# A change to a kernel

A Trainium2 kernel in raw Bass. Each change is traced through the code before it is run; then its result is given, and at the end why.

## The inputs

From the reference program:

~~~python
D_MODEL = 1024
BATCH = 1
SEQ = 256
DEPTH = 2
GRID_W = 64
CTX_LEN = 256
N_MIXERS = 4
Q_BLOCK = 128
CHUNK = 64
ROPE_THETA = 10000.0
NORM_EPS = 1e-6
N_MOD = 9
D_FF = 2816
DIFF_HEADS = 8
DIFF_HEAD_DIM = D_MODEL // DIFF_HEADS // 2
RET_HEADS = 4
RET_KEY_DIM = D_MODEL // RET_HEADS
RET_VAL_DIM = 2 * D_MODEL // RET_HEADS
HGRN_EXPAND = 128
HGRN_HEADS = D_MODEL // HGRN_EXPAND
HGRN_KEY_DIM = HGRN_EXPAND
HGRN_VAL_DIM = D_MODEL // HGRN_HEADS
GQA_HEAD_DIM = 128
GQA_Q_HEADS = D_MODEL // GQA_HEAD_DIM
GQA_KV_HEADS = 2
GQA_GROUP = GQA_Q_HEADS // GQA_KV_HEADS
kernel_name = "hybrid_interleaved_diffusion_trunk"
_drawn_inputs = setup_inputs
def setup_inputs(seed: int = 0) -> dict:
    key = jax.random.key(seed)
    ks = jax.random.split(key, 32)
    D, F = D_MODEL, D_FF
    cnt = [len(range(m, DEPTH, N_MIXERS)) for m in range(N_MIXERS)]
    nA, nB, nC, nD = cnt
    def nrm(i, shape, scale):
        return jax.random.normal(ks[i], shape, jnp.float32) * scale
    gqa_in = D + 2 * GQA_KV_HEADS * GQA_HEAD_DIM
    return {
        "x": nrm(0, (BATCH, SEQ, D), 1.0),
        "c": nrm(1, (BATCH, D), 1.0),
        "ctx": nrm(2, (BATCH, CTX_LEN, D), 1.0),
        "c_ctx": nrm(3, (D,), 1.0),
        "mod_w": nrm(4, (DEPTH, D, N_MOD * D), 0.5 * D ** -0.5),
        "mod_b": nrm(5, (DEPTH, N_MOD * D), 0.02),
        "ffn1_w13": nrm(6, (DEPTH, D, 2 * F), D ** -0.5),
        "ffn1_w2": nrm(7, (DEPTH, F, D), F ** -0.5),
        "ffn2_w13": nrm(8, (DEPTH, D, 2 * F), D ** -0.5),
        "ffn2_w2": nrm(9, (DEPTH, F, D), F ** -0.5),
        "diff_w_in": nrm(10, (nA, D, 3 * D), D ** -0.5),
        "diff_w_out": nrm(11, (nA, D, D), D ** -0.5),
        "diff_lambda": nrm(12, (nA, 4, DIFF_HEAD_DIM), 0.1),
        "diff_subln_g": 1.0 + nrm(13, (nA, 2 * DIFF_HEAD_DIM), 0.02),
        "ret_w_in": nrm(14, (nB, D, 6 * D), D ** -0.5),
        "ret_w_out": nrm(15, (nB, 2 * D, D), (2 * D) ** -0.5),
        "ret_decay_exp": 5.0 + jnp.arange(RET_HEADS, dtype=jnp.float32) + nrm(16, (nB, 2, RET_HEADS), 0.1),
        "hgrn_w_in": nrm(17, (nC, D, 5 * D), D ** -0.5),
        "hgrn_w_out": nrm(18, (nC, D, D), D ** -0.5),
        "hgrn_lb_logits": nrm(19, (DEPTH, D), 0.1),
        "hgrn_norm_g": 1.0 + nrm(20, (nC, HGRN_VAL_DIM), 0.02),
        "gqa_w_in": nrm(21, (nD, D, gqa_in), D ** -0.5),
        "gqa_w_out": nrm(22, (nD, D, D), D ** -0.5),
        "gqa_q_norm_g": 1.0 + nrm(23, (nD, GQA_HEAD_DIM), 0.02),
        "gqa_k_norm_g": 1.0 + nrm(24, (nD, GQA_HEAD_DIM), 0.02),
        "final_norm_g": 1.0 + nrm(25, (D,), 0.02),
    }
def setup_inputs(seed=0):
    import zlib
    import numpy as np
    out = dict(_drawn_inputs(seed))
    spreads = {}
    factors = {'diff_lambda': 3.766, 'diff_subln_g': 8.0, 'final_norm_g': 2.808}
    for name, (base, spread) in spreads.items():
        noise = np.random.default_rng([zlib.crc32(name.encode()), seed]).standard_normal(out[name].shape)
        drawn = base * np.exp(spread * noise) if base else spread * noise
        out[name] = __import__('jax').numpy.asarray(drawn.astype(out[name].dtype))
    for name, factor in factors.items():
        out[name] = (out[name] * factor).astype(out[name].dtype)
    return out
~~~

## The kernel

This version passes the check below. Parts that the changes do not touch are left out, as marked.

~~~python
from contextlib import ExitStack
import concourse.bass as bass
from concourse import mybir
import numpy as np
ALU = mybir.AluOpType
ACT = mybir.ActivationFunctionType
AX = mybir.AxisListType
F32 = mybir.dt.float32
F32R = mybir.dt.float32r
P = 128
D = 1024
DT = D // P
LAT = 256
CTX = 256
TOK = LAT + CTX
TT = TOK // P
F = 2816
FT = F // P
DEPTH = 2
# ... lines 20 to 23 left out
GRID_W = 64
THETA = 10000.0
CW = 256
W2_ROWS = (6, 5, 6, 5)
UP_PAIRS = F // CW
DH = 8
DD = 64
# ... lines 31 to 40 stand in the diff
UNITS = DEPTH * MODT // 2
START_UNITS = 2 * DT // 2
START_ROW_SHIFTS = ()
START_ROWS = [(part, d) for d in range(DT) for part in ("scale", "shift") if part == "scale" or d in START_ROW_SHIFTS]
START_MADE = [("shift", d) for d in range(DT) if d not in START_ROW_SHIFTS]
UNIT_STEPS = 4
PIECE = DT * CW // 2
UP_UNITS = 2 * UP_PAIRS - 1
G_STEPS = 18
def rope_rows(n_tokens, head_dim):
    nq = head_dim // 4
    t = np.arange(n_tokens, dtype=np.float32)
    row, col = np.floor(t / GRID_W).astype(np.float32), np.mod(t, GRID_W).astype(np.float32)
# ... lines 54 to 78 left out
def plan():
    phases = []
    at = dict(q=0, sa=0, sb=0, n=0, x=0, u=0, xh=0, nm=0, st=0, sq=0, fold=0, half=0, xp=0, unit=START_UNITS, fa=0)
    def add(kind, q=0, s=0, sa=0, sb=0, n=0, x=0, u=0, **kw):
# ... lines 83 to 96 left out
    for L in range(DEPTH):
        last = L == DEPTH - 1
# ... lines 99 to 119 left out
    for before, ph in zip(phases, phases[1:]):
# ... lines 121 to 126 left out
def row(t, i):
    if isinstance(i, int):
        return t[:, i, :]
    return t[:, bass.ds(i, 1), :].rearrange("p a b -> p (a b)")
def trunk(nc, tokens, columns, cond_rows, row_params, mod_start, mod_rows, f1_w13, f1_w2, f2_w13, f2_w2,
# ... lines 132 to 136 left out
    with ExitStack() as stack:
        def sb(name, shape, dt=F32, where=stack):
            return where.enter_context(nc.sbuf_tensor(name, shape, dt))
        def sem(name):
            return stack.enter_context(nc.semaphore(name))
        hT = sb("hT", [P, DT, TOK])
        xh = sb("xh", [P, DT, TOK], F32R)
        xl = sb("xl", [P, DT, TOK], F32R)
        raw = sb("raw", [P, 4, PIECE])
        cond_row = raw[:, 2:4, :]
        wh = sb("wh", [P, 2, 8, CW], F32R)
        wl = sb("wl", [P, 2, 8, CW], F32R)
        tmp = sb("tmp", [P, 5, TOK])
# ... lines 150 to 162 left out
        modw = sb("modw", [P, 2 * DT * P])
        modw_slot = modw[:].rearrange("p (s k) -> p s k", s=2)
        later, earlier, twice = (modw[:, n * 2 * LAT:(n + 1) * 2 * LAT].rearrange("p (k t) -> p k t", k=2)
                                 for n in range(3))
        ex_odd = modw[:].rearrange("p (b j t) -> p b j t", b=2, j=2)
        with ExitStack() as g:
            uh = sb("uh", [P, FT, TOK], F32R, where=g)
            ul = sb("ul", [P, FT, TOK], F32R, where=g)
        with ExitStack() as g:
# ... lines 172 to 177 stand in the diff
        extra_hi, extra_lo = (flat(uh[:, a:a + 4, :]).rearrange("p (k c) -> p k c", c=CW) for a in (4, 8))
        region = sb("region", [P, 2 * FT * TOK])
        taken = [0]
        def part(*shape, at=None):
            a = taken[0] if at is None else at
            n = int(np.prod(shape))
            taken[0] = a + n
            assert taken[0] <= 2 * FT * TOK
            names = "abcd"[:len(shape)]
            flat = region[:, a:a + n]
            if len(shape) == 1:
                return flat
            return flat.rearrange(f"p ({' '.join(names)}) -> p {' '.join(names)}",
                                  **{k: v for k, v in zip(names[1:], shape[1:])})
# ... lines 192 to 195 left out
        start_w = {tile: (part(DT, P) if tile in START_MADE else part(D))
                   for d in range(DT) for tile in (("shift", d), ("scale", d))}
        start_sq = [part(TOK) for _ in range(DT)]
        start_end = taken[0] - DT * TOK
# ... lines 200 to 202 left out
            return region[:, a:a + D], region[:, a + D:a + 2 * D]
        qk = part(2 * DH, TOK, at=0)
        vd = part(TT, D)
# ... lines 206 to 212 stand in the diff
        rroped = part(2, 2, LAT, at=taken[0] - TT * LAT)
        qr = part(DT, LAT)
        kr = part(DT, TOK)
        orawr = part(2 * D // P, LAT, at=taken[0] - DT * TOK)
        ylast = part(DT, LAT, at=0)
# ... lines 218 to 223 left out
        lam2, lam_e, neglam, subg = cols(2), cols(2), cols(1), cols(1)
# ... lines 225 to 230 left out
        pt = stack.enter_context(nc.psum_tensor("pt", [P, 8, TOK], F32))
        SUM, BC = 7, 6
        raw_landed = [sem(f"raw_landed{n}") for n in range(4)]
        hi_ready = sem("hi_ready")
        lo_ready = sem("lo_ready")
        chunk_done = sem("chunk_done")
        first_tile_done = [sem("first_tile_done0"), sem("first_tile_done1")]
        half_done, sq_folded = sem("half_done"), sem("sq_folded")
        evac = [sem("evac0"), sem("evac1")]
# ... lines 240 to 262 left out
        rope_landed, swapped, rope_terms, roped = (sem("rope_landed"), sem("swapped"), sem("rope_terms"),
                                                   sem("roped"))
# ... lines 265 to 268 left out
        pv_done, o_squared = sem("pv_done"), sem("o_squared")
        hvar_ready, hrstd_ready = sem("hvar_ready"), sem("hrstd_ready")
        o_scaled, o_turned, o_hi = sem("o_scaled"), sem("o_turned"), sem("o_hi")
# ... lines 272 to 328 left out
        def _(sp):
# ... lines 330 to 366 left out
            for ph in phases:
# ... lines 368 to 381 left out
                elif kind in ("diff_qk", "diff_v", "ret_q", "ret_k", "ret_mix", "ret_gate"):
                    w, col0, count = {"diff_qk": (diff_w_in, 0, 4), "diff_v": (diff_w_in, 2 * D, 2),
# ... lines 384 to 411 left out
        def _(pool):
# ... lines 413 to 421 left out
            def add(ph, e, T):
# ... lines 423 to 425 left out
                nc.gpsimd.tensor_tensor(ssq[:, 0:T], ssq[:, 0:T], tmp[:, e % 2, 0:T], ALU.add).then_inc(sq_added, 1)
            for ph in phases:
# ... lines 428 to 436 left out
                if ph.get("units"):
# ... lines 438 to 444 left out
                    if kind == "up" and ph["L"] == 0 and ph["f"] == 2:
                        pool.wait_ge(probs_turned, V)
                    if u0 == START_UNITS:
                        pool.wait_ge(lo_ready, 4)
                    for e in range(2):
                        fetch(u0, e, u0 // (MODT // 2))
                    for L in range(DEPTH):
                        a = max(u0 + 1, L * MODT // 2)
                        b = min(u0 + ph["units"], (L + 1) * MODT // 2)
                        if a < b:
                            with pool.Fori(a, b) as u:
# ... lines 456 to 465 stand in the diff
                if kind == "down":
                    clear(ph)
                    for e in range(POOLED):
                        add(ph, e, ph["T"])
                elif kind == "diff_attn":
                    for h in range(DH):
                        pool.wait_ge(hvar_ready, h + 1)
                        cut = slice(TT * h, TT * (h + 1))
                        nc.gpsimd.tensor_tensor(hrstd[:, cut], hvar[:, cut], nhalf.to_broadcast([P, TT]), ALU.pow).then_inc(hrstd_ready, 1)
# ... lines 475 to 485 left out
        def _(act):
# ... lines 487 to 489 left out
            def split(pair, s, rows=DT, late=False, pieces=(0, 1)):
                act.wait_ge(chunk_done, 2 * pair + s - 1)
                for p in pieces:
                    part_rows, k0 = halves_of(rows)[p], p * halves_of(rows)[0]
                    slot = raw_slot(late, s, p)
                    act.wait_ge(raw_landed[slot], 16 * raw_count(late, pair, s))
                    nc.scalar.copy(flat(wh[:, s, k0:k0 + part_rows]), raw[:, slot, 0:part_rows * CW]).then_inc(hi_ready, 1)
            def tile_done(set_use, s, t, n):
                if t == 0:
                    act.wait_ge(first_tile_done[s], set_use + 1)
                else:
                    act.wait_ge(chunk_done, n + 1)
            def square(d, cut):
                nc.scalar.activation(tmp[:, d % 2, cut], hT[:, d, cut], ACT.Square).then_inc(sq_ready, 1)
            def half_squares(ph, half):
                before = ph["before"]
                for t in range(2):
                    act.wait_ge(evac[half], 2 * (before[("sa", "sb")[half]] + 2 - half) + t + 1)
                    act.wait_ge(sq_added, (1 + POOLED) * (ph["n"] - 1) + POOLED + t)
                    square(POOLED + t, slice(half * LAT, (half + 1) * LAT))
            def copy_out(ph, dst, T, i, s, factor=1.0):
                for t in range(2):
                    tile_done((ph["sa"], ph["sb"])[s] + i, s, t, 2 * (ph["q"] + i) + s)
                    nc.scalar.activation(row(dst, 4 * i + 2 * s + t)[:, 0:T], pt[:, 2 * s + t, 0:T], ACT.Copy,
                                         scale=factor).then_inc(evac[s], 1)
                split(ph["q"] + i + 1, s, late=is_late(ph))
            def exps(u, b):
                nk = TOK if u % 2 == 0 else CTX
                act.wait_ge(shifted, 2 * u + b + 1)
                if u >= 2:
                    act.wait_ge(probs_turned, 2 * (u - 2) + b + 1)
                for j in range(2):
                    nc.scalar.activation(ex(u, b)[:, j, 0:nk], pt[:, 2 * b + j, 0:nk], ACT.Exp,
                                         bias=shift[:, 2 * b + j:2 * b + j + 1],
                                         accum_out=masses(u, b)[:, j:j + 1]).then_inc(exped, 1)
# ... lines 525 to 531 left out
            def decay_exps(h):
                act.wait_ge(dec_sum, h + 1)
                nc.scalar.activation(dec[:, h % 2, 0:2], dec[:, h % 2, 0:2], ACT.Exp).then_inc(dec_exp, 1)
                for k in range(2):
                    nc.scalar.activation(dec[:, h % 2, 2 + k], gap, ACT.Exp, scale=lgam[:, h:h + 1],
                                         bias=bias_f[:, 2 * h + k:2 * h + k + 1]).then_inc(dec_exp, 1)
                    nc.scalar.activation(tmp[:, 2 + h % 2, k * LAT:(k + 1) * LAT], gap, ACT.Exp,
                                         scale=nlgam[:, RH + h:RH + h + 1],
# ... lines 540 to 560 left out
            for n_ph, ph in enumerate(phases):
# ... lines 562 to 613 left out
                elif kind == "up":
# ... lines 615 to 618 left out
                    def pair(i):
# ... lines 620 to 632 left out
                        for t in range(2):
                            if T == LAT:
                                act.wait_ge(u_made, 2 * i + t + 1)
                            else:
                                act.wait_ge(evac[1], 2 * (s0[1] + i) + t + 1)
                            nc.scalar.copy(row(uh, 2 * i + t)[:, 0:T], tmp[:, 2 + t, 0:T]).then_inc(u_hi_done, 1)
# ... lines 639 to 642 left out
                elif kind == "down":
                    nc_, n = len(ph["rows"]), ph["n"]
                    for m in range(4 * nc_):
                        j, e = divmod(m, nc_)
                        if e == nc_ - 1 and not (ph["split"] and j == 3):
                            for t in range(2):
                                act.wait_ge(evac[j % 2], 2 * (s0[j % 2] + j // 2) + t + 1)
# ... lines 650 to 653 left out
                elif kind in ("diff_qk", "ret_q", "ret_k"):
                    dst, T = {"diff_qk": (qk, TOK), "ret_q": (qr, LAT), "ret_k": (kr, TOK)}[kind]
# ... lines 656 to 672 left out
                    if kind == "diff_qk":
                        with act.Fori(0, 2) as i:
                            for s in range(2):
                                copy_out(ph, dst, T, i, s, factor=DD ** -0.5)
                    with act.Fori(2, 4) as i:
# ... lines 678 to 698 stand in the diff
                        act.wait_ge(probs_turned, 2 * u + b + 1)
                        if u >= 2:
# ... lines 701 to 727 stand in the diff
                        nc.scalar.copy(yhl[:, 2 * b:2 * b + 2, 0:LAT],
                                       pt[:, b, :].rearrange("p (d t) -> p d t", d=2)).then_inc(y_hi, 1)
                    def square_r(h):
# ... lines 731 to 733 left out
                        nc.scalar.activation(tmp[:, 0:2, :].rearrange("p a c -> p (a c)"),
                                             orawr[:, 4 * h:4 * h + 4, :].rearrange("p a c -> p (a c)"),
                                             ACT.Square).then_inc(rsquared, 1)
                    act.wait_ge(roped, 2 * 2 * DH)
# ... lines 738 to 747 left out
                elif kind == "ret_gate":
                    def gate_pair(i):
                        for s in range(2):
                            for t in range(2):
                                tile_done(s0[s] + i, s, t, 2 * (q0 + i) + s)
                                nc.scalar.activation(tmp[:, t, 0:LAT], pt[:, 2 * s + t, 0:LAT], ACT.Silu).then_inc(evac[s], 1)
                            split(q0 + i + 1, s, late=late)
                            for t in range(2):
                                act.wait_ge(gated, 4 * i + 2 * s + t + 1)
                                nc.scalar.copy(row(oh, 4 * i + 2 * s + t), tmp[:, 2 + t, 0:LAT]).then_inc(gate_hi, 1)
# ... lines 758 to 762 left out
        def _(dve):
# ... lines 764 to 766 left out
            def rest(chunk, s, rows=DT, late=False, pieces=(0, 1)):
                for p in pieces:
                    part_rows, k0 = halves_of(rows)[p], p * halves_of(rows)[0]
                    cut = slice(k0, k0 + part_rows)
                    dve.wait_ge(hi_ready, 2 * chunk + p + 1)
                    nc.vector.tensor_tensor(flat(wl[:, s, cut]), raw[:, raw_slot(late, s, p), 0:part_rows * CW],
                                            flat(wh[:, s, cut].bitcast(F32)), ALU.subtract).then_inc(lo_ready, 1)
# ... lines 774 to 781 left out
            def tile_done(set_use, s, t, n):
                if t == 0:
                    dve.wait_ge(first_tile_done[s], set_use + 1)
                else:
                    dve.wait_ge(chunk_done, n + 1)
# ... lines 787 to 815 left out
                        dve.wait_ge(first_tile_done[half], before[("sa", "sb")[half]] + 3 - half)
# ... lines 817 to 926 left out
            for n_ph, ph in enumerate(phases):
# ... lines 928 to 1083 left out
                elif kind == "down":
                    nc_ = len(ph["rows"])
                    dve.wait_ge(gate_ready, ph["n"])
                    for m in range(4 * nc_):
                        j, e = divmod(m, nc_)
                        g = j % 2
                        if e == nc_ - 1 and not (ph["split"] and j == 3):
                            for t in range(2):
# ... lines 1092 to 1103 left out
                                ins.then_inc(evac[g], 1)
# ... lines 1105 to 1119 left out
                elif kind == "ret_k":
                    before = ph["before"]
                    dve.wait_ge(rope_landed, 32)
                    for h in range(RH):
                        dve.wait_ge(evac[h % 2], 2 * ((before["sa"], before["sb"])[h % 2] + h // 2 + 1))
# ... lines 1125 to 1128 left out
                    for i in range(2):
                        for s in range(2):
                            h = 2 * i + s
                            rest(2 * (q0 + i + 1) + s, s, late=late)
# ... lines 1133 to 1135 left out
                            dve.wait_ge(evac[s], 2 * (s0[s] + i + 1))
                            rope_pair(RH + h, h % 2, kr[:, 2 * h:2 * h + 2, 0:LAT])
                            if h == 2:
# ... lines 1139 to 1166 stand in the diff
                        dve.wait_ge(scored, 2 * u + b + 1)
                        nc.vector.tensor_reduce(shift[:, 2 * b:2 * b + 2], pt[:, 2 * b:2 * b + 2, 0:nk], AX.X, ALU.max,
                                                negate=True).then_inc(shifted, 1)
                    def ratios(u):
# ... lines 1171 to 1176 left out
                        nc.vector.scalar_tensor_tensor(ratio[:, 0:2], m[:, 0:4:2], neglam, ratio[:, 2:4], ALU.mult,
                                                       ALU.mult).then_inc(ratio_ready, 1)
                        dve.wait_ge(ratio_ready, 2 * u + 2)
                    def mix(u, b):
                        nk = TOK if u % 2 == 0 else CTX
                        e = ex(u, b)
                        nc.vector.scalar_tensor_tensor(e[:, 0, 0:nk], e[:, 1, 0:nk], ratio[:, b:b + 1],
                                                       e[:, 0, 0:nk], ALU.mult, ALU.add).then_inc(mixed, 1)
                    def square_masses(h):
                        if h >= 2:
                            dve.wait_ge(hvar_ready, h - 1)
                        m0 = mass[:, 8 * (h % 2):8 * (h % 2) + 8:2]
# ... lines 1189 to 1194 stand in the diff
                        dve.wait_ge(mass_squared, h + 1)
                        nc.vector.scalar_tensor_tensor(hvar[:, TT * h:TT * (h + 1)], o_sums[:, TT * (h % 2):TT * (h % 2 + 1)], 1.0 / P,
                                                       mass_eps[:, TT * (h % 2):TT * (h % 2 + 1)], ALU.mult,
                                                       ALU.add).then_inc(hvar_ready, 1)
                    def scale_o(h):
                        dve.wait_ge(hrstd_ready, h + 1)
                        if h >= 2:
# ... lines 1202 to 1212 stand in the diff
                            if v % 2:
                                ratios(v // 2)
                                mix(v // 2, 0)
                            if v % 4 == 3:
# ... lines 1217 to 1224 stand in the diff
                        if v + 2 < V:
                            row_max(v // 2 + 1, v % 2)
                elif kind == "ret_mix":
# ... lines 1228 to 1231 left out
                    def sum_halves(h, s):
                        tiles = orawr[:, 4 * h + 2 * s:4 * h + 2 * s + 2, :]
                        halves = pt[:, 4 + 2 * s:6 + 2 * s, :].rearrange("p b (j t) -> p b j t", j=2)
                        dve.wait_ge(chunk_done, 2 * (q0 + h) + s + 1)
# ... lines 1236 to 1238 left out
                    def fold_r(h):
                        dve.wait_ge(rsquared, h + 1)
                        nc.vector.tensor_tensor(tmp[:, 0, :], tmp[:, 0, :], tmp[:, 1, :], ALU.add).then_inc(rfolded, 1)
                        if h < RH - 1:
                            dve.wait_ge(rfolded, 2 * h + 1)
                            nc.vector.tensor_tensor(qr[:, 2 * h, :], tmp[:, 0, 0:LAT], tmp[:, 0, LAT:], ALU.add).then_inc(rfolded, 1)
# ... lines 1245 to 1262 left out
                    mean(hvar[:, 0:2 * RH], pt[:, SUM, 0:2 * RH], RV).then_inc(rvar, 1)
# ... lines 1264 to 1289 left out
        def _(pe):
# ... lines 1291 to 1297 left out
            def products(chunk, s, out_set, use, nk, hi, lo, T, start, stop, between=None, by_row=None, weights=None):
                w_hi, w_lo = weights or (wh[:, s], wl[:, s])
                def one(t, k, parts):
                    a, b = start and k == 0, stop and k == nk - 1
                    cut = slice(t * P, (t + 1) * P)
                    bank = pt[:, 2 * out_set + t, 0:T]
# ... lines 1304 to 1338 left out
                else:
                    for k in range(nk):
                        a = one(0, k, ("hi", "lo"))
                    if stop:
                        a.then_inc(first_tile_done[out_set], 1)
# ... lines 1344 to 1347 left out
                b.then_inc(chunk_done, 1)
            def claim(s, set_use, t):
                if not (isinstance(set_use, int) and set_use == 0):
                    pe.wait_ge(evac[s], 2 * set_use - 1 + t)
            def piece(chunk, k):
                for p, row0 in enumerate((0, halves_of(DT)[0])):
                    if k == row0:
                        pe.wait_ge(lo_ready, 2 * chunk + p + 1)
# ... lines 1356 to 1362 left out
            def start_products(d):
                halves = TOK // LAT
                for s in range(2):
                    pe.wait_ge(lo_ready, 2 * (d // (DT // 2)) + s + 1)
                    if s == 0:
                        pe.wait_ge(x_hi_done, halves * (d + 1))
                    for t in range(2):
                        cut, bank = slice(t * P, (t + 1) * P), pt[:, 2 * s + t, :]
                        nc.tensor.matmul(bank, wh[:, s, d, cut], xh[:, d, :], start=(d == 0), stop=False)
                        nc.tensor.matmul(bank, wl[:, s, d, cut], xh[:, d, :], start=False, stop=False)
                pe.wait_ge(x_ready, d + 1)
                for s in range(2):
                    for t in range(2):
                        cut, bank = slice(t * P, (t + 1) * P), pt[:, 2 * s + t, :]
                        ins = nc.tensor.matmul(bank, wh[:, s, d, cut], xl[:, d, :], start=False, stop=(d == DT - 1))
                        if d == DT - 1:
                            ins.then_inc((first_tile_done[s], chunk_done)[t], 1)
# ... lines 1380 to 1385 stand in the diff
                    half = slice(j * DD, (j + 1) * DD)
                    ins = nc.tensor.matmul(pt[:, 2 * b + j, 0:nk],
# ... lines 1388 to 1393 stand in the diff
                if h:
                    pe.wait_ge(x_ready, head_x + h)
                for b in range(TT):
                    cut = slice(b * P, (b + 1) * P)
                    ins = nc.tensor.transpose(pt[:, SUM, cut], tmp[:, 2 + h % 2, cut], ident)
                ins.then_inc(o_turned, 1)
            def x_tiles(T):
                return (lambda k: xh[:, k, 0:T]), (lambda k: xl[:, k, 0:T])
# ... lines 1402 to 1429 left out
            def score_r(h):
                b0 = 0 if h else 4
                pe.wait_ge(roped, 2 * DH + 2 * RH + 2 * (h + 1))
# ... lines 1433 to 1468 left out
            def linear_pair(ph, i, T, beside=(), extra=False):
                hi, lo = x_tiles(T)
                if ph["kind"] == "up" and T == LAT:
                    hi, lo = (lambda k: xh[:, k, :]), None
# ... lines 1473 to 1564 left out
            for ph in phases:
                kind, q0, s0, T = ph["kind"], ph["q"], (ph["sa"], ph["sb"]), ph.get("T")
# ... lines 1567 to 1576 left out
                elif kind in ("diff_qk", "ret_q", "ret_gate"):
                    count, T = {"diff_qk": (4, TOK), "ret_q": (2, LAT), "ret_gate": (4, LAT)}[kind]
# ... lines 1579 to 1583 left out
                        linear_pair(ph, 0, T, [lambda: [sum_r(h) for h in range(RH)], spread_r])
                    with pe.Fori(1, count) as i:
                        linear_pair(ph, i, T)
# ... lines 1587 to 1613 stand in the diff
                        pe.wait_ge(mixed, 2 * u + b + 1)
                        if u or b:
                            pe.wait_ge(probs_ready, 2 * u + b)
# ... lines 1617 to 1644 stand in the diff
                    hi, lo = x_tiles(TOK)
                    pe.wait_ge(x_even, ph["xp"])
                    pe.wait_ge(x_odd, ph["xp"])
                    for i in range(2):
                        for s in range(2):
                            products(2 * (q0 + i) + s, s, s, s0[s] + i, DT, hi, lo, TOK, True, True)
# ... lines 1651 to 1664 left out
                elif kind == "down":
                    nc_, x0, u0 = len(ph["rows"]), ph["x"], ph["u"]
                    if ph["f"] and T == LAT:
                        hi, lo = (lambda k: uh[:, k, :]), None
# ... lines 1669 to 1675 stand in the diff
                    for m in range((3 if ph["split"] else 4) * nc_):
                        j, e = divmod(m, nc_)
                        k0, rows_, g = first_row(ph, e), ph["rows"][e], j % 2
                        by_row = None
                        h_, l_ = (lambda k, k0=k0: hi(k0 + k)), (lo and (lambda k, k0=k0: lo(k0 + k)))
# ... lines 1681 to 1691 left out
                    if ph["split"]:
# ... lines 1693 to 1697 left out
                        for i, (m, e, half) in enumerate(passes):
                            cut = slice(half * LAT, (half + 1) * LAT)
                            first, final = half not in halves[:i], half not in halves[i + 1:]
                            fresh = all(m != before for before, _, _ in passes[:i])
                            spent = all(m != after for after, _, _ in passes[i + 1:])
                            for t in range(2):
                                if first:
                                    claim(half, s0[half] + 2 - half, t)
                                bank = pt[:, 2 * half + t, 0:LAT]
# ... lines 1707 to 1730 left out
def laid_out(inputs):
    a = {name: np.asarray(v) for name, v in inputs.items()}
    both = np.concatenate([a["x"][0], a["ctx"][0]])
    cond = np.stack([a["c"][0], a["c_ctx"]])
    ret_cols = np.concatenate([np.arange(2 * D).reshape(-1, RK)[:, rope_order()].reshape(-1), np.arange(2 * D, a["ret_w_in"].shape[2])])
    first = a["mod_w"][0][:, 0:D].reshape(DT, P, DT, P)
# ... lines 1737 to 1763 left out
~~~

## The check

Each version is built for the chip and then run in the instruction-level simulator with its race detector on. The run must end, and the outputs must be finite and agree with the reference within bounds. A version can fail by a data race, a semaphore race, a deadlock, NaN or inf, wrong values, a read of memory that it has not written, or a refusal by the build. The simulator fills memory that was never written with NaN and refuses most reads of bytes that still belong to an earlier tile.

## Change 1, to the kernel above

~~~diff
--- before.py
+++ after.py
@@ -31,10 +31,18 @@
 LAM_INIT = 0.8 - 0.6 * float(np.exp(np.float64(0.0)))
 V = 4 * DH
 TURN_LAG = 4
-AT_SQUARE, AT_HI = TURN_LAG + 5, TURN_LAG + 10
-AT_MEAN, AT_SCALE, AT_LO = TURN_LAG + 6, TURN_LAG + 7, TURN_LAG + 10
-AT_TURN = TURN_LAG + 10
+AT_VALUES = (TURN_LAG + 3, TURN_LAG + 4)
+AT_SQUARES, AT_HI = (TURN_LAG + 4, TURN_LAG + 5), TURN_LAG + 9
+AT_MEAN, AT_SCALE, AT_LO = TURN_LAG + 5, TURN_LAG + 6, TURN_LAG + 9
+AT_TURN = TURN_LAG + 9
 V_STEPS = 4 * (DH - 1) + AT_HI + 1
+FILL = 2 * DT
+FILL_STEPS = ((1, (4, 4, 4, 4)), (6, (2,) * 8), (15, (3, 2, 2, 2, 2, 2, 3)), (23, (3, 2, 2, 2, 2, 2, 3)))
+AT_FILLED = {5: 0, 14: 1, 22: 2, 30: 3}
+AT_SPLIT, AT_REST = {4: (-1, 1), 15: (0, 0), 32: (0, 1)}, {4: (-1, 1), 16: (0, 0), 33: (0, 1)}
+ROPE_ORDER = [r for h in range(DH) for r in (h, DH + h)]
+ROPES_FIRST = 8
+AT_ROPE = {6 + 2 * n: ROPES_FIRST + 2 + n for n in range(6)}
 RH = 4
 RK = 256
 RV = 512
@@ -172,6 +180,8 @@
             ohl = sb("ohl", [P, 2 * D // P, TOK], F32R, where=g)
             oh, ol = ohl[:, :, 0:LAT], ohl[:, :, LAT:TOK]
         with ExitStack() as g:
+            head_out = sb("head_out", [P, 2 * DH, TOK], F32R, where=g)
+        with ExitStack() as g:
             xn = sb("xn", [P, 2, TT, D], F32R, where=g)
             aTr = sb("aTr", [P, 2, TT, LAT], F32R, where=g)
             yhl = sb("yhl", [P, DT, TOK], F32R, where=g)
@@ -206,7 +216,7 @@
         ex_even = part(2, 2, TOK)
         aTd = part(2, TT, LAT)
         droped = part(2, LAT)
-        other_rows = part(2 * DH, LAT, at=taken[0] - 2 * LAT - 2 * TT * LAT - 4 * TOK)
+        other_rows = part(2 * DH, LAT)
         xs_at = 2 * TT * D + 2 * TT * LAT
         xs = part(DT, TOK, at=xs_at)
         dec = part(2, TT, LAT)
@@ -456,10 +466,10 @@
                                 for e in range(2):
                                     fetch(u, e, L)
                 if kind == "diff_v":
-                    for s in range(2):
-                        pool.wait_ge(evac[s], 2 * (ph["sa"], ph["sb"])[s])
                     n = DD // 4
                     for g in range(4):
+                        for s in range(2):
+                            pool.wait_ge(evac[s], 2 * ((ph["sa"], ph["sb"])[s] - 3 + g))
                         for b in range(P // n):
                             pool.dma_start(other_rows[b * n:(b + 1) * n, 4 * g:4 * g + 4, :],
                                            qk[(b ^ 1) * n:((b ^ 1) + 1) * n, 4 * g:4 * g + 4, 0:LAT]).then_inc(swap_landed[g], 16)
@@ -678,21 +688,17 @@
                         for s in range(2):
                             copy_out(ph, dst, T, i, s)
                 elif kind == "diff_v":
-                    dst, count = vd, 2
                     act.wait_ge(lam_step, 2)
                     nc.scalar.activation(lam_e, lam2, ACT.Exp).then_inc(lam_exp, 1)
-                    def values_out(i, last=False):
-                        for s in range(2):
-                            for b in range(2):
-                                tile_done(s0[s] + i, s, b, 2 * (q0 + i) + s)
-                                nc.scalar.copy(dst[:, 2 * b:2 * b + 2, bass.ds((2 * i + s) * CW, CW)],
-                                               pt[:, 2 * s + b, :].rearrange("p (a c) -> p a c", a=2)).then_inc(evac[s], 1)
-                                if last and s == 1 and b == 0:
-                                    exps(0, 0)
-                            if not (last and s == 1):
-                                split(q0 + i + 1, s, late=late)
-                    for i in range(count):
-                        values_out(i, last=(i == count - 1))
+                    for s in range(2):
+                        for b in range(2):
+                            tile_done(s0[s], s, b, 2 * q0 + s)
+                            nc.scalar.copy(vd[:, 2 * b:2 * b + 2, s * CW:(s + 1) * CW],
+                                           pt[:, 2 * s + b, :].rearrange("p (a c) -> p a c", a=2)).then_inc(evac[s], 1)
+                            if s == 1 and b == 0:
+                                exps(0, 0)
+                        if s == 0:
+                            split(q0 + 1, 0, late=late)
                 elif kind == "diff_attn":
                     def turn_out(u, b):
                         k0, nt = (0, TT) if u % 2 == 0 else (TT // 2, TT // 2)
@@ -701,27 +707,39 @@
                             act.wait_ge(pv_done, u - 1)
                         nc.scalar.copy(aTd[:, u % 2, k0:k0 + nt, b * P:(b + 1) * P],
                                        pt[:, 4, k0 * P:(k0 + nt) * P].rearrange("p (k c) -> p k c", k=nt)).then_inc(probs_ready, 1)
-                    def square_o(h):
-                        act.wait_ge(pv_done, 2 * h + 2)
-                        if h >= 2:
+                    values = ph["before"]
+                    def filled(f):
+                        s, b = divmod(f, 2)
+                        tile_done((values["sa"], values["sb"])[s] + 1, s, b, 2 * (values["q"] + 1) + s)
+                        nc.scalar.copy(vd[:, 2 * b:2 * b + 2, (2 + s) * CW:(3 + s) * CW],
+                                       pt[:, 6, :].rearrange("p (a c) -> p a c", a=2)).then_inc(evac[s], 1)
+                    def squares_o(h, g):
+                        act.wait_ge(pv_done, 2 * h + g + 1)
+                        if h >= 2 and g == 0:
                             act.wait_ge(hvar_ready, h - 1)
-                        for b in range(TT):
+                        for b in range(2 * g, 2 * g + 2):
                             at = TT * (h % 2) + b
-                            nc.scalar.activation(tmp[:, 0, b * P:(b + 1) * P], pt[:, 5 + h % 2, b * P:(b + 1) * P], ACT.Square,
+                            nc.scalar.activation(tmp[:, 0, b * P:(b + 1) * P], pt[:, 5, b * P:(b + 1) * P], ACT.Square,
                                                  accum_out=o_sums[:, at:at + 1]).then_inc(o_squared, 1)
                     def hi_o(h):
                         act.wait_ge(o_turned, h + 1)
-                        nc.scalar.activation(xh[:, h, :], pt[:, SUM, :], ACT.Copy, scale=subg).then_inc(o_hi, 1)
+                        nc.scalar.activation(head_out[:, h, :], pt[:, SUM, :], ACT.Copy, scale=subg).then_inc(o_hi, 1)
                     for v in range(V_STEPS):
+                        if AT_SQUARES[1] <= v < AT_SQUARES[1] + 4 * DH and (v - AT_SQUARES[1]) % 4 == 0:
+                            squares_o((v - AT_SQUARES[1]) // 4, 1)
                         if TURN_LAG <= v < V + TURN_LAG:
                             turn_out((v - TURN_LAG) // 2, (v - TURN_LAG) % 2)
                         if 0 < v < V:
                             exps(v // 2, v % 2)
-                        if v == 4:
-                            split(q0, 1, late=late)
-                        for at, step in ((AT_SQUARE, square_o), (AT_HI, hi_o)):
-                            if at <= v < at + 4 * DH and (v - at) % 4 == 0:
-                                step((v - at) // 4)
+                        if v in AT_FILLED:
+                            filled(AT_FILLED[v])
+                        if v in AT_SPLIT:
+                            pair, s = AT_SPLIT[v]
+                            split(q0 + pair, s, late=late)
+                        if AT_SQUARES[0] <= v < AT_SQUARES[0] + 4 * DH and (v - AT_SQUARES[0]) % 4 == 0:
+                            squares_o((v - AT_SQUARES[0]) // 4, 0)
+                        if AT_HI <= v < AT_HI + 4 * DH and (v - AT_HI) % 4 == 0:
+                            hi_o((v - AT_HI) // 4)
                 elif kind == "ret_mix":
                     def rows_hi(h, b):
                         act.wait_ge(y_made, 4 * h + b + 1)
@@ -1139,28 +1157,27 @@
                                 probs(0)
                     decays(1)
                 elif kind == "diff_v":
-                    count = 2
                     dve.wait_ge(lam_exp, 1)
                     nc.vector.tensor_tensor(neglam, lam_e[:, 1:2], lam_e[:, 0:1], ALU.subtract).then_inc(lam_step, 1)
                     dve.wait_ge(lam_step, 3)
                     nc.vector.tensor_scalar(neglam, neglam, -LAM_INIT, None, ALU.add).then_inc(lam_step, 1)
                     nc.vector.tensor_scalar(subg, gcols[:, DT:DT + 1], 1.0 - LAM_INIT, None, ALU.mult).then_inc(lam_step, 1)
                     dve.wait_ge(lam_step, 5)
-                    def rope(r, bank, tile):
+                    def rope(n):
+                        r = ROPE_ORDER[n]
+                        tile, other = qk[:, r, 0:LAT], tmp[:, (1, 4)[n % 2], 0:LAT]
                         dve.wait_ge(swap_landed[r // 4], 16 * P * 4 // DD)
-                        nc.vector.tensor_tensor(tmp[:, bank % 2, 0:LAT], other_rows[:, r, :], droped[:, 1], ALU.mult).then_inc(rope_terms, 1)
+                        nc.vector.tensor_tensor(other, other_rows[:, r, :], droped[:, 1], ALU.mult).then_inc(rope_terms, 1)
                         nc.vector.tensor_tensor(tile, tile, droped[:, 0], ALU.mult).then_inc(rope_terms, 1)
-                        dve.wait_ge(rope_terms, 2 * r + 2)
-                        nc.vector.tensor_tensor(tile, tile, tmp[:, bank % 2, 0:LAT], ALU.add).then_inc(roped, 1)
+                        dve.wait_ge(rope_terms, 2 * n + 2)
+                        nc.vector.tensor_tensor(tile, tile, other, ALU.add).then_inc(roped, 1)
                     dve.wait_ge(rope_landed, 16)
                     for s in range(2):
                         dve.wait_ge(evac[s], 2 * s0[s])
-                    for i in range(count):
-                        for s in range(2):
-                            for e in range(4):
-                                rope(8 * i + 4 * s + e, 4 + e, row(qk, 8 * i + 4 * s + e)[:, 0:LAT])
-                            if not (i == count - 1 and s == 1):
-                                rest(2 * (q0 + i + 1) + s, s, late=late)
+                    for n in range(ROPES_FIRST):
+                        if n == ROPES_FIRST - 2:
+                            rest(2 * (q0 + 1), 0, late=late)
+                        rope(n)
                 elif kind == "diff_attn":
                     def row_max(u, b):
                         nk = TOK if u % 2 == 0 else CTX
@@ -1189,6 +1206,8 @@
                         nc.vector.scalar_tensor_tensor(mass_eps[:, TT * (h % 2):TT * (h % 2 + 1)], m0, EPS, m0, ALU.mult,
                                                        ALU.mult).then_inc(mass_squared, 1)
                     row_max(0, 0)
+                    rope(ROPES_FIRST)
+                    rope(ROPES_FIRST + 1)
                     row_max(0, 1)
                     def mean_o(h):
                         dve.wait_ge(o_squared, TT * (h + 1))
@@ -1202,11 +1221,11 @@
                             dve.wait_ge(o_turned, h - 1)
                         factors = hrstd[:, TT * h:TT * (h + 1)].rearrange("p (b o) -> p b o", o=1).broadcast_to([P, TT, P])
                         nc.vector.tensor_tensor(tmp[:, 2 + h % 2, :].rearrange("p (b d) -> p b d", b=TT),
-                                                pt[:, 5 + h % 2, :].rearrange("p (b d) -> p b d", b=TT), factors,
+                                                pt[:, 5, :].rearrange("p (b d) -> p b d", b=TT), factors,
                                                 ALU.mult).then_inc(o_scaled, 1)
                     def lo_o(h):
                         dve.wait_ge(o_hi, h + 1)
-                        nc.vector.scalar_tensor_tensor(xl[:, h, :], pt[:, SUM, :], subg, xh[:, h, :].bitcast(F32),
+                        nc.vector.scalar_tensor_tensor(head_out[:, DH + h, :], pt[:, SUM, :], subg, head_out[:, h, :].bitcast(F32),
                                                        ALU.mult, ALU.subtract).then_inc(x_ready, 1)
                     for v in range(V_STEPS):
                         if v < V:
@@ -1217,8 +1236,11 @@
                                 square_masses(v // 4)
                         if v % 2 == 0 and 0 < v <= V:
                             mix(v // 2 - 1, 1)
-                        if v == 4:
-                            rest(2 * q0 + 1, 1)
+                        if v in AT_REST:
+                            pair, s = AT_REST[v]
+                            rest(2 * (q0 + pair) + s, s, late=late)
+                        if v in AT_ROPE:
+                            rope(AT_ROPE[v])
                         for at, step in ((AT_MEAN, mean_o), (AT_SCALE, scale_o), (AT_LO, lo_o)):
                             if at <= v < at + 4 * DH and (v - at) % 4 == 0:
                                 step((v - at) // 4)
@@ -1380,6 +1402,8 @@
             def score(u, b):
                 h, g = u // 2, u % 2
                 nk, k0 = (TOK, 0) if g == 0 else (CTX, LAT)
+                if g == 0 and b == 0:
+                    pe.wait_ge(roped, 2 * (h + 1))
                 if u:
                     pe.wait_ge(exped, 4 * (u - 1) + 2 * b + 2)
                 for j in range(2):
@@ -1388,6 +1412,11 @@
                                            qk[half, h, g * LAT + b * P:g * LAT + (b + 1) * P],
                                            qk[half, DH + h, k0:k0 + nk], start=True, stop=True)
                 ins.then_inc(scored, 1)
+            def value_products(at, s, n, k):
+                cut = slice(n * P, (n + 1) * P)
+                nc.tensor.matmul(at, xh[:, k, cut], wh[:, s, k, :], start=(k == 0), stop=False)
+                nc.tensor.matmul(at, xh[:, k, cut], wl[:, s, k, :], start=False, stop=False)
+                return nc.tensor.matmul(at, xl[:, k, cut], wh[:, s, k, :], start=False, stop=(k == DT - 1))
             head_x = next(ph["x"] for ph in phases if ph["kind"] == "diff_attn")
             def turn_head(h):
                 pe.wait_ge(o_scaled, h + 1)
@@ -1587,27 +1616,19 @@
                     if kind == "diff_qk":
                         pe.wait_ge(unit_step, UNIT_STEPS * (ph["unit"] + ph["units"] - START_UNITS))
                 elif kind == "diff_v":
-                    count = 2
-                    def natural_pair(i, last=False):
-                        for s in range(2):
-                            pe.wait_ge(lo_ready, 2 * (2 * (q0 + i) + s + 1))
-                            claim(s, s0[s] + i, 1)
-                            for n in range(TT):
-                                at = pt[:, 2 * s + n // 2, (n % 2) * CW:(n % 2 + 1) * CW]
-                                cut = slice(n * P, (n + 1) * P)
-                                for k in range(DT):
-                                    nc.tensor.matmul(at, xh[:, k, cut], wh[:, s, k, :], start=(k == 0), stop=False)
-                                    nc.tensor.matmul(at, xh[:, k, cut], wl[:, s, k, :], start=False, stop=False)
-                                    ins = nc.tensor.matmul(at, xl[:, k, cut], wh[:, s, k, :], start=False, stop=(k == DT - 1))
-                                if n == 1:
-                                    ins.then_inc(first_tile_done[s], 1)
-                                if n == 1 and s == 1 and last:
-                                    pe.wait_ge(evac[0], 2 * (s0[0] + count))
-                                    pe.wait_ge(roped, DH + 1)
-                                    score(0, 0)
-                            ins.then_inc(chunk_done, 1)
-                    natural_pair(0)
-                    natural_pair(1, last=True)
+                    for s in range(2):
+                        pe.wait_ge(lo_ready, 2 * (2 * q0 + s + 1))
+                        claim(s, s0[s], 1)
+                        for n in range(TT):
+                            at = pt[:, 2 * s + n // 2, (n % 2) * CW:(n % 2 + 1) * CW]
+                            for k in range(DT):
+                                ins = value_products(at, s, n, k)
+                            if n == 1:
+                                ins.then_inc(first_tile_done[s], 1)
+                            if n == 1 and s == 1:
+                                pe.wait_ge(evac[0], 2 * (s0[0] + 1))
+                                score(0, 0)
+                        ins.then_inc(chunk_done, 1)
                 elif kind == "diff_attn":
                     def turn_probs(u, b):
                         k0 = 0 if u % 2 == 0 else TT // 2
@@ -1617,28 +1638,49 @@
                         for k in range(k0, TT):
                             ins = turn(pt[:, 4, k * P:(k + 1) * P], ex(u, b)[:, 0, (k - k0) * P:(k - k0 + 1) * P])
                         ins.then_inc(probs_turned, 1)
+                    before = ph["before"]
+                    def fill(f, a, b):
+                        s, half = divmod(f, 2)
+                        if a == 0:
+                            if half == 0:
+                                pe.wait_ge(lo_ready, 2 * (2 * (before["q"] + 1) + s + 1))
+                            if f:
+                                was, t = divmod(f - 1, 2)
+                                pe.wait_ge(evac[was], 2 * ((before["sa"], before["sb"])[was] + 1) + t + 1)
+                        for i in range(a, b):
+                            n, k = 2 * half + i // DT, i % DT
+                            ins = value_products(pt[:, 6, (n % 2) * CW:(n % 2 + 1) * CW], s, n, k)
+                        if b == FILL:
+                            ins.then_inc((first_tile_done[s], chunk_done)[half], 1)
+                    def fills(v):
+                        for f, (first, counts) in enumerate(FILL_STEPS):
+                            if first <= v < first + len(counts):
+                                a = sum(counts[:v - first])
+                                fill(f, a, a + counts[v - first])
                     def values(u):
                         h, g = u // 2, u % 2
                         k0 = 0 if g == 0 else TT // 2
                         pe.wait_ge(probs_ready, 2 * u + 2)
-                        if g == 0 and h >= 2:
-                            pe.wait_ge(o_scaled, h - 1)
+                        if g == 0 and h:
+                            pe.wait_ge(o_scaled, h)
+                        if g == 0 and h in (4, 6):
+                            pe.wait_ge(evac[h // 2 - 2], 2 * ((before["sa"], before["sb"])[h // 2 - 2] + 2))
                         for b in range(LAT // P):
                             at = g * LAT + b * P
                             for k in range(k0, TT):
-                                ins = nc.tensor.matmul(pt[:, 5 + h % 2, at:at + P], aTd[:, u % 2, k, b * P:(b + 1) * P],
+                                ins = nc.tensor.matmul(pt[:, 5, at:at + P], aTd[:, u % 2, k, b * P:(b + 1) * P],
                                                        vd[:, k, h * P:(h + 1) * P], start=(k == k0), stop=(k == TT - 1))
                         ins.then_inc(pv_done, 1)
-                    for s in range(2):
-                        pe.wait_ge(evac[s], 2 * s0[s])
-                    pe.wait_ge(roped, 16)
+                    pe.wait_ge(evac[1], 2 * (before["sb"] + 1))
                     for v in range(V_STEPS):
                         if 0 < v < V:
                             score(v // 2, v % 2)
+                        fills(v)
                         if TURN_LAG <= v < V + TURN_LAG:
                             turn_probs((v - TURN_LAG) // 2, (v - TURN_LAG) % 2)
-                        if TURN_LAG + 2 <= v < V + TURN_LAG + 2 and (v - TURN_LAG) % 2 == 0:
-                            values((v - TURN_LAG) // 2 - 1)
+                        for g in range(2):
+                            if AT_VALUES[g] <= v < AT_VALUES[g] + 4 * DH and (v - AT_VALUES[g]) % 4 == 0:
+                                values(2 * ((v - AT_VALUES[g]) // 4) + g)
                         if AT_TURN <= v < AT_TURN + 4 * (DH - 2) and (v - AT_TURN) % 4 == 0:
                             turn_head((v - AT_TURN) // 4)
                 elif kind == "ret_k":
@@ -1669,7 +1711,7 @@
                     elif ph["f"]:
                         hi, lo = (lambda k: uh[:, k, 0:T]), (lambda k: ul[:, k, 0:T])
                     elif ph["L"] == 0:
-                        hi, lo = x_tiles(T)
+                        hi, lo = (lambda k: head_out[:, k, 0:T]), (lambda k: head_out[:, DH + k, 0:T])
                     else:
                         hi, lo = (lambda k: ohl[:, k, :]), None
                     ready, upto = (u_ready, u0 - FT) if ph["f"] else (x_ready, x0 - sum(ph["rows"]))
~~~

### Trace

1. Hunks in order.
- Constants: `AT_VALUES`=(7,8), `AT_SQUARES`=(8,9), `AT_MEAN`=9, `AT_SCALE`=10, `AT_HI`=`AT_LO`=`AT_TURN`=13, `V_STEPS`=42, `FILL`=16, fill, split, rest and rope tables.
- New `head_out` [P,16,512] F32R in its own closed scope.
- `other_rows` gets its own bytes in `region`.
- Pool: the `evac` waits move inside the `g` loop.
- ACT `diff_v`: only pair 0 is copied out.
- ACT `diff_attn`: `filled` reads bank 6, `squares_o` reads bank 5, `hi_o` writes `head_out`, three splits.
- DVE `diff_v`: `rope(n)` in head order, 8 ropes, scratch `tmp[:,1]`/`tmp[:,4]`.
- DVE `diff_attn`: ropes 8 to 15, `scale_o` on bank 5, `lo_o` into `head_out`, three rests.
- PE: `score` waits `roped`; `value_products`; `diff_v` shortened; `fill` into bank 6; `values` into bank 5 only.
- PE `down` of layer 0 reads `head_out`.

2. Space. `head_out` is 32 KiB per partition, below `uh`+`ul` (88 KiB) in a sibling scope, so the peak is unchanged. Is `region` overrun? It holds 2·22·512 = 22528 floats. `qk` 8192 + `vd` 4096 + `ex_even` 2048 + `aTd` 2048 + `droped` 512 = 16896, and `other_rows` 4096 ends at 20992. The assert holds.

3. Aliasing of `head_out`. It starts where `uh` starts, so `head_out[:,4:12]` lies on `extra_hi`, `extra_lo` (`uh[:,4:12]`). The users of these are in omitted lines. Each `head_out[:,h]` is written by `hi_o(h)`, and `[:,DH+h]` by `lo_o(h)` after `o_hi ≥ h+1`. `down` waits on `x_ready`, which `lo_o` still increments, so all 16 rows are written under that name first.

4. Pool swap. Let S be `s0[s]` of `diff_v`; `diff_qk` uses set uses S-4 to S-1. `copy_out` i writes rows 4i to 4i+3 and brings `evac[s]` to 2(S-4+i+1) = 2(S-3+i). The wait `2 * (... - 3 + g)` equals this for i=g. The partner rows `(b ^ 1)` are in the same row group. `rope` writes `qk[:, r]` only after `swap_landed[r // 4]` reaches 128 = 8 DMAs × 16, the full count.

5. Rope order. `roped ≥ 2(h+1)` covers n ≤ 2h+1, rows h and DH+h. Ropes 0 to 9 come before v=0; `AT_ROPE` puts n=10 to 15 at v=6,8,…,16. Head 7 scores at v=28, and head 4 at v=16 needs n=9. No cycle arises. The total stays 16. Scratch: rope n+2 rewrites `other`; DVE has waited `rope_terms ≥ 2(n+1)+2`, increments of later DVE instructions than the add of n. `squares_o` uses `tmp[:,0]`, `scale_o` uses rows 2 and 3, so rows 1 and 4 are clear of both; other users of `tmp[:,4]` are in omitted lines.

6. Banks 0 to 3. `score(0,0)` follows `evac[0] ≥ 2(S0+1)`, both copies of banks 0,1. `exps(0,0)` waits `shifted ≥ 1`; DVE issues `rest(2(q0+1),0)` at n=6 before `row_max(0,0)`, and that rest needs `split(q0+1,0)`, which ACT issues earlier. `score(0,1)` follows `evac[1] ≥ 2(sb+1)`. Both are closed by these waits.

7. Fills. The counts sum to 16 each: steps 1–4, 6–13, 15–21, 23–29; `filled` at 5, 14, 22, 30 follows each. `fill(1)` waits `evac[0] ≥ 2sa+3`, `fill(2)` 2sa+4, `fill(3)` `evac[1] ≥ 2sb+3`: each is the increment of the previous `filled`. `tile_done` waits `first_tile_done[s] ≥ use+2` or `chunk_done ≥ 2(q+1)+s+1`, the increments of `fill`. Within bank 6 group n=0 ends before `start=True` of n=1, and the Trainium skill, "PSUM — Partial Sum Buffer", states that this clears bits, not data. `values` for h=4 (v=23) waits for `filled(1)` (v=14); h=6 (v=31) waits `evac[1] ≥ 2sb+4`, `filled(3)` at v=30. Bank 6 is `BC`; its earlier readers are in omitted lines, and the old `values` wrote it at a similar point.

8. Weights. `diff_attn` has q0 = q+2 (the old `split(q0,1)` followed `split(q+2,0)`). ACT order: split(q+1,0), (q+1,1) at v=4, (q+2,0) at v=15, (q+2,1) at v=32, chunk order kept for `hi_ready`. Split (q+2,0) waits `chunk_done ≥ 2q+3`, the end of `fill(1)`; (q+2,1) waits 2q+4, the end of `fill(3)`. `fill(2)` at v=15 needs `lo_ready ≥ 4q+8`, reached by the rest at v=4. `wh` and `wl` are not overwritten early.

9. Bank 5, first head. PE `values(0)` at v=7 writes columns 0:256; ACT `squares_o(0,0)` at v=8 reads them after `pv_done ≥ 1`. PE `values(1)` at v=8 writes columns 256:512 of the same bank. Is it ordered after the ACT read? It waits `probs_ready ≥ 4`, given by `turn_out(1,1)` at ACT v=7, which precedes `squares_o(0,0)` at the end of v=8. PE's other waits in v=8, before `values(1)`: `score(4,0)` needs `roped ≥ 6`, from DVE, and `exped ≥ 14`, from `exps(3,0)` at v=6; `fill(1)` at a=4 has no wait; `turn_probs(2,0)` needs `probs_ready ≥ 4` (v=7) and `mixed ≥ 5`, from `mix(2,0)` at DVE v=5. None comes from ACT after v=7.

10. The other direction. Is `squares_o(0,0)` ordered after `values(1)`? Its wait is `pv_done ≥ 1` only. Before it in ACT v=8: `turn_out(2,0)` waits `probs_turned ≥ 5` and `pv_done ≥ 1`; PE increments the former just before `values(1)`. `exps(4,0)` waits `shifted ≥ 9`, which follows `score(4,0)`, also before `values(1)`, and `probs_turned ≥ 5`. Nothing orders the two. PE starts `values(1)` right after `turn_probs(2,0)`, while ACT runs one copy, two exps, then the squares on bank 5. The Trainium skill, "PSUM — Partial Sum Buffer", states that two engines on one bank and quadrant collide even at disjoint columns, and that guards go by bank. All 128 partitions are shared. The old `square_o` waited `pv_done ≥ 2h+2`, after both writes. The same gap recurs for every head, for h=3 at v=20 and h=7 at v=36. This is an unordered PE write against an ACT read in one bank, at disjoint addresses.

11. Rest of bank 5. `squares_o(h,1)` waits `pv_done ≥ 2h+2`. `scale_o(h)` follows `hrstd_ready`, `hvar_ready` and `o_squared ≥ 4(h+1)`, so it comes after all ACT reads. `values(2h)` at v=7+4h waits `o_scaled ≥ h`, issued at DVE v=6+4h. Is there a cycle? DVE `mean_o(0)` at v=9 needs `squares_o(0,1)`, first in ACT v=9, needing PE v=8. DVE then reaches `row_max` for `exps` at v=11. Dependences run backward in v, so none forms.

12. Bank 7. `turn_head(h)` at v=13+4h waits `o_scaled ≥ h+1` and `x_ready ≥ head_x+h`; `hi_o`, `lo_o` follow in a chain. For h=6, `hi_o` at v=37 needs a `turn_head(6)` in omitted lines, as before; `values(14)` at v=35 needs `scale_o(6)` at v=34, which waits `o_turned ≥ 5` from v=29.

13. Weighing. Semaphore counts, space and data flow close on printed lines. One fault stands: steps 9 and 10, the PE write of `values(2h+1)` and the ACT reads of `squares_o(h,0)` share bank 5 with no ordering, on every head. The addresses are disjoint, so a detector that tracks bytes alone, or only actual overlap in time, could let it through; one that tracks banks flags it at head 0, v=8. The forecast is a data race by PSUM bank conflict, with a pass as the main alternative.

Verdict before the run: it fails with a data race (chance of passing: 40 in 100).

### Result

The version failed with a data race.

~~~text
PsumBankConflict: PSUM bank conflict (core 0): Activation READ(pt) and the earlier PE WRITE(pt) both use PSUM bank 5, partitions 0-31, and nothing orders them: the earlier instruction is PE instruction #2584 and engine Activation is only synchronized with PE instructions through #2580.
Prior Instruction I-7720 :  PE Matmult out=[dt.float32@pt_set+2944:[[4096, 128], [1, 128]]] in=[dt.float32@region_set+11264:[[22528, 128], [1, 128]], dt.float32@region_set+16256:[[22528, 128], [1, 128]]] start_tensor_calc=False stop_tensor_calc=True tile_size=(128, 128) tile_position=(0, 0)  update:S[pv_done]++1
Current Instruction I-1782 : ACT Activation wait:S[pv_done]>=1 out=[dt.float32@tmp_set:[[2560, 128], [1, 128]], dt.float32@small_set+51:[[192, 128], [1, 1]]] in=[dt.float32@pt_set+2560:[[4096, 128], [1, 128]], 0, 1, 0] func=ActivationFunctionType.Square  update:S[o_squared]++1
~~~

## Trying a fix

Steps 9 and 10 found this: PE #2584, writing at 2944, is the last matmul of `values(1)`; I-1782, reading at 2560 behind `pv_done` ≥ 1, is the first square of `squares_o(0, 0)`. Both squares calls must wait for the head's two writes to bank 5.

~~~diff
--- before.py
+++ after.py
@@ -715,5 +715,5 @@
                                        pt[:, 6, :].rearrange("p (a c) -> p a c", a=2)).then_inc(evac[s], 1)
                     def squares_o(h, g):
-                        act.wait_ge(pv_done, 2 * h + g + 1)
+                        act.wait_ge(pv_done, 2 * h + 2)
                         if h >= 2 and g == 0:
                             act.wait_ge(hvar_ready, h - 1)
~~~

With `pv_done` ≥ 2h+2, both squares calls follow `values(2h+1)`; `values(2h+2)` already waits for `o_scaled` ≥ h+1. No cycle forms: `values(2h+1)` at v=8+4h needs `turn_out` from v=7+4h and nothing later from ACT. Counts and space stay unchanged. The remaining risk is a hidden fault in omitted lines: users of `tmp[:, 4]`, bank 6, the `late` raw slots or bytes under `head_out`. A pass is the likelier result. Chance of passing: 80 in 100.

The patched version passed the check.

The pass confirms that the stronger wait orders both calls' reads of bank 5 after the head's writes, and that the risks the forecast named do not fail this check; the patched version was not run on a chip. The patch cures the fault. It gives up letting `squares_o(h, 0)` overlap `values(2 * h + 1)`; the two calls stay at separate steps. The printed lines show no second place to mend.

## Why change 1 failed

The rule comes from the message and from the Trainium skill, "PSUM — Partial Sum Buffer": two engines must be ordered per bank and quadrant, even at disjoint columns. By that page an overlap on a chip raises a collision error and can give the reader wrong data, so the harm is real (not run). Before the change, `square_o` waited `pv_done, 2 * h + 2` ahead of all four reads.

The trace in hindsight. Steps 9 and 10 decided it. One sentence of step 11 is false: dependences do not all run backward in v. At DVE v=9, `row_max(5, 1)` waits `scored ≥ 12`, which `score(5, 1)` gives at PE v=11. No cycle forms all the same: `score(5, 1)` comes first in PE v=11 and needs only `exped ≥ 20` from ACT v=9, and `values(2)` waits for `scale_o(0)` after it. The last clause of step 7 is false too: before the change the first write of bank 6 in `diff_attn` was that of `values(2)` at v=10, while `fill(0)` now writes the bank from v=1. The doubt in step 13 is settled: the detector tracks bank and partitions, and it flags missing order at disjoint addresses. Steps 3, 5, 7 and 12 rested on left-out lines: users of `extra_hi`/`extra_lo`, of `tmp[:,4]` and of bank 6, and the last `turn_head` calls. The patched version keeps those parts, so they clear the simulator's check; this settles nothing about the chip.

To carry over. When a change lets ACT or DVE start reading one part of a PSUM bank after a partial completion count, check whether PE still writes other columns of that bank in the same 32-partition quadrant. The reader's wait must cover the last such write, or the writer must wait for the read.
